# A change to a kernel

A Trainium2 kernel in Tile. Each change is traced through the code before it is run; then its result is given, and at the end why.

## The inputs

From the reference program:

~~~python
D_MODEL = 1024
BATCH = 1
SEQ = 1024
DEPTH = 1
DEC_BATCH = 1
DEC_SEQ = 32
PAST_LEN = 256
CHUNK = 64
GLA_HEADS = 4
GLA_DK = 64
GLA_DV = 128
GLA_LR = 16
GLA_GATE_TAU = 16.0
GDN_HEADS = 4
GDN_DK = 128
GDN_DV = 128
CONV_W = 4
GLA_QK = GLA_HEADS * GLA_DK
GLA_V = GLA_HEADS * GLA_DV
GDN_QK = GDN_HEADS * GDN_DK
GDN_V = GDN_HEADS * GDN_DV
GDN_QKV = 2 * GDN_QK + GDN_V
D_MIX = GLA_V + GDN_V
IN_SIZES = (GLA_QK, GLA_QK, GLA_V, GLA_LR, GLA_V, GDN_QKV, GDN_HEADS, GDN_HEADS, GDN_V)
N_IN = GLA_QK * 2 + GLA_V * 2 + GLA_LR + GDN_QKV + 2 * GDN_HEADS + GDN_V
PEER_HEADS = 8
PEER_QDIM = 256
PEER_HALF = PEER_QDIM // 2
N_KEYS = 128
N_EXPERTS = N_KEYS * N_KEYS
PEER_TOPK = 16
PEER_BLOCK = 256
NORM_EPS = 1e-6
kernel_name = "hymba_gla_gdn_peer_stream_step"
_drawn_inputs = setup_inputs
def setup_inputs(seed: int = 0) -> dict:
    key = jax.random.key(seed)
    ks = jax.random.split(key, 24)
    f32 = jnp.float32
    nrm = lambda k, shape, scale: jax.random.normal(k, shape, f32) * scale
    dt = jnp.exp(jax.random.uniform(ks[12], (DEPTH, GDN_HEADS), f32, math.log(1e-3), math.log(1e-1)))
    return {
        "x_prompt": nrm(ks[0], (BATCH, SEQ, D_MODEL), 1.0),
        "x_sample": nrm(ks[1], (DEC_BATCH, DEC_SEQ, D_MODEL), 1.0),
        "state_gla": nrm(ks[2], (DEPTH, DEC_BATCH, GLA_HEADS, GLA_DK, GLA_DV), 0.1),
        "state_gdn": nrm(ks[3], (DEPTH, DEC_BATCH, GDN_HEADS, GDN_DK, GDN_DV), 0.1),
        "state_gdn_conv": nrm(ks[4], (DEPTH, DEC_BATCH, CONV_W - 1, GDN_QKV), 1.0),
        "norm_mix_w": 1.0 + nrm(ks[5], (DEPTH, D_MODEL), 0.02),
        "w_in": nrm(ks[6], (DEPTH, D_MODEL, N_IN), D_MODEL ** -0.5),
        "gla_w_gk2": nrm(ks[7], (DEPTH, GLA_LR, GLA_QK), GLA_LR ** -0.5),
        "gla_b_gk": nrm(ks[8], (DEPTH, GLA_QK), 0.1),
        "gla_norm_w": 1.0 + nrm(ks[9], (DEPTH, GLA_DV), 0.02),
        "gdn_conv_w": nrm(ks[10], (DEPTH, CONV_W, GDN_QKV), CONV_W ** -0.5),
        "gdn_a_log": jnp.log(jax.random.uniform(ks[11], (DEPTH, GDN_HEADS), f32, 1.0, 16.0)),
        "gdn_dt_bias": jnp.log(jnp.expm1(dt)),
        "gdn_norm_w": 1.0 + nrm(ks[13], (DEPTH, GDN_DV), 0.02),
        "w_out": nrm(ks[14], (DEPTH, D_MIX, D_MODEL), D_MIX ** -0.5),
        "norm_ffn_w": 1.0 + nrm(ks[15], (DEPTH, D_MODEL), 0.02),
        "peer_wq": nrm(ks[16], (DEPTH, D_MODEL, PEER_HEADS * PEER_QDIM), D_MODEL ** -0.5),
        "peer_k1": nrm(ks[17], (DEPTH, PEER_HEADS, N_KEYS, PEER_HALF), PEER_HALF ** -0.5),
        "peer_k2": nrm(ks[18], (DEPTH, PEER_HEADS, N_KEYS, PEER_HALF), PEER_HALF ** -0.5),
        "peer_u": nrm(ks[19], (DEPTH, N_EXPERTS, D_MODEL), D_MODEL ** -0.5),
        "peer_v": nrm(ks[20], (DEPTH, N_EXPERTS, D_MODEL), D_MODEL ** -0.5),
        "norm_final_w": 1.0 + nrm(ks[21], (D_MODEL,), 0.02),
    }
def setup_inputs(seed=0):
    import zlib
    import numpy as np
    out = dict(_drawn_inputs(seed))
    spreads = {}
    factors = {'gla_norm_w': 6.87,
     'gdn_norm_w': 7.304,
     'norm_ffn_w': 8.0,
     'peer_wq': 4.343,
     'peer_k1': 4.385,
     'peer_k2': 4.439,
     'peer_u': 4.698,
     'peer_v': 4.214,
     'norm_final_w': 2.745}
    for name, (base, spread) in spreads.items():
        noise = np.random.default_rng([zlib.crc32(name.encode()), seed]).standard_normal(out[name].shape)
        drawn = base * np.exp(spread * noise) if base else spread * noise
        out[name] = __import__('jax').numpy.asarray(drawn.astype(out[name].dtype))
    for name, factor in factors.items():
        out[name] = (out[name] * factor).astype(out[name].dtype)
    return out
~~~

## The kernel

This version passes the check below. Parts that the changes do not touch are left out, as marked.

~~~python
from contextlib import ExitStack
from itertools import chain
import numpy as np
import concourse.bass as bass
import concourse.tile as tile
from concourse import mybir
from concourse._compat import with_exitstack
from concourse.masks import make_identity
F32 = mybir.dt.float32
F32R = mybir.dt.float32r
I32 = mybir.dt.int32
U32 = mybir.dt.uint32
U8 = mybir.dt.uint8
U16 = mybir.dt.uint16
BF16 = mybir.dt.bfloat16
AF = mybir.ActivationFunctionType
ALU = mybir.AluOpType
AX = mybir.AxisListType
P = 128
D = 1024
KB = D // P
SEQ = 1024
DEC = 32
NT = SEQ // P
NTOK = SEQ + DEC
TILES = list(range(NT)) + ["S"]
EPS = 1e-6
NEG = -3.0e38
TOPK = 16
NCAND = 50
LENS = [16, 8, 5, 4, 3, 2, 2, 2]
OFFS = [0, 16, 24, 29, 33, 36, 38, 40, 42, 43, 44, 45, 46, 47, 48, 49]
PROJ = [[0, 1, "S"], [2, 3, 4], [5, 6, 7]]
GROUPS = [[0], [1, "S"], [2, 3], [4, 5], [6, 7]]
DENSE = [2, 3, 4, 5, "S"]
HALVES = [9, 8]
CB = 4
BY_SLOT = [1, 6, 7]
POOLED = [0, 1, 6, 7]
OB = 2
SB = {"s_w2k_128": 9, "s_w1k_256": 4, "s_w1k_64": 6, "s_qh": 2}
COMING = {1: [0, 1], 2: [2, 3]}
CP = 2
BGN = [0, 0, 14, 14, 14, 14, 14, 14, 14]
GMN = 1
GORD = [2, 3, "S", 4, 5]
GN = 3
WB = 2
WS = 0
UB = 3
VB = 5
NG = NT + 1 - len(DENSE)
WDB = 3
EARLY = [0]
SHARED = []
SH = 4
SP0 = 2
W2 = 10
TM = 4
GT = 32
def bc(ap, shape):
    return ap.to_broadcast(shape)
@with_exitstack
def layer_kernel(ctx: ExitStack, tc: tile.TileContext, A: dict):
    nc = tc.nc
    mm = nc.tensor.matmul
    const = ctx.enter_context(tc.tile_pool(name="const", bufs=1))
    dram = ctx.enter_context(tc.tile_pool(name="dram", bufs=1, space=bass.MemoryType.DRAM))
    psum = ctx.enter_context(tc.tile_pool(name="psum", bufs=1, space=bass.MemoryType.PSUM))
    gs = ctx.enter_context(tc.tile_pool(name="gs", bufs=1, side="right"))
    rctx = ExitStack()
    rt = rctx.enter_context(tc.tile_pool(name="rt", bufs=1))
    mctx = ExitStack()
    mc = mctx.enter_context(tc.tile_pool(name="mc", bufs=1))
    mx = mctx.enter_context(tc.tile_pool(name="mx", bufs=1))
    nbank = [0]
    def bank(name, stream=None):
        if stream is None:
            nbank[0] += 1
            stream = ("rt", "gla", "rt", "gla", "gdA", "gdB")[nbank[0] % 6]
        return psum.tile([P, 512], F32, name=name, tag=stream, bufs=1 if stream in ("gdA", "gdB") else 2)
    def mixer_tables():
        tc.keep_in_program_order(nc.scalar.preload_act_table_set("natural_log_exp_and_others"))
    mixer_tables()
    ident = const.tile([P, P], F32, name="ident")
    make_identity(nc, ident)
    ones = const.tile([P, P], F32, name="ones")
    nc.gpsimd.memset(ones, 1.0)
    eps = const.tile([P, 1], F32, name="eps")
    nc.vector.memset(eps, EPS)
    tri = mc.tile([P, P], F32, name="tri")
# ... lines 92 to 94 left out
    stc = mc.tile([P, P], F32, name="stc")
# ... lines 96 to 98 left out
    iota128 = const.tile([P, P], F32, name="iota128")
    nc.gpsimd.iota(iota128, pattern=[[1, P]], base=0, channel_multiplier=0,
                   allow_small_or_imprecise_dtypes=True)
    offs = const.tile([P, 15], F32, name="offs")
    for q in range(15):
        nc.gpsimd.memset(offs[:, q:q + 1], float(OFFS[q + 1]))
    noffs = const.tile([P, 15], F32, name="noffs")
    nc.vector.tensor_scalar(noffs, offs, -1.0, 1.0, op0=ALU.mult, op1=ALU.add)
    def row_bcast(name, src, n, pool):
        t = pool.tile([P, n], F32, name=name)
        nc.sync.dma_start(t, bass.AP(tensor=src.tensor, offset=src.offset, ap=[[0, P], [1, n]]))
        return t
    def ntok(t):
        return DEC if t == "S" else P
    xres, h2d, xdram = {}, {}, {}
    MD = sum(ntok(t) for t in DENSE)
    dcol = {t: i * P for i, t in enumerate(DENSE)}
    h2Td = dram.tile([P, KB, MD], F32, name="h2Td")
    where, d_sm, d_qk, d_cv, d_tm = {}, [], [], [], []
    for g, ts in enumerate(PROJ):
        for i, t in enumerate(ts):
            where[t] = g, i
        n = i * P + ntok(t)
        d_sm.append(dram.tile([64, n], F32, name=f"d_sm{g}"))
        d_qk.append(dram.tile([P, 4, n], F32, name=f"d_qk{g}"))
        d_cv.append(dram.tile([P, 12, n], F32, name=f"d_cv{g}"))
        d_tm.append(dram.tile([3, n, 512], F32, name=f"d_tm{g}"))
    gd = dram.tile([P, P // CB, MD // GT, CB * GT], F32, name="gd")
    def rms_scale(x, n, pool):
        ss = pool.tile([P, 1], F32, name="rs_ss", bufs=3)
        if pool.name == "rt":
            junk = rt.tile([P, D], BF16, name="rs_junk", tag="T")
        elif pool.name == "dv":
            junk = dn.tile([P, D], BF16, name="rs_junk", tag="w", bufs=2)
        else:
            junk = gp.tile([P, D], F32, name="rs_junk", tag="vg", bufs=VB)
        nc.scalar.activation(junk[:n], x, AF.Square, accum_out=ss[:n])
        return inverse_rms(ss, n, pool)
    def inverse_rms(ss, n, pool):
        r = pool.tile([P, 1], F32, name="rs_r", bufs=3)
        nc.scalar.activation(r[:n], ss[:n], AF.Ln, bias=eps[:n], scale=1.0 / D)
        nc.scalar.activation(r[:n], r[:n], AF.Exp, scale=-0.5)
        return r
    def transpose_rows(dst, off, src, n, halves=(0, 1), stream=None):
        for half in halves:
            p = bank("ptr", stream)
            for j in range(4):
                b = (half * 4 + j if len(halves) == 2 else j) * P
                nc.tensor.transpose(p[:, j * P:j * P + n], src[:n, b:b + P],
                                    ident[:n, :n])
            nc.scalar.copy(dst[:, half * 4:half * 4 + 4, off:off + n],
                           p.rearrange("p (j t) -> p j t", j=4)[:, :, :n])
    def col(t):
        return SEQ if t == "S" else t * P
    def split(hi, lo, x):
        nc.scalar.copy(hi, x)
        nc.vector.tensor_tensor(lo, x, hi.bitcast(F32), op=ALU.subtract)
        return hi, lo
    def mm3(out, a, b, first, last, **kw):
        mm(out, a[0], b[0], start=first, stop=False, **kw)
        mm(out, a[1], b[0], start=False, stop=False, **kw)
        mm(out, a[0], b[1], start=False, stop=last, **kw)
    aA, egA, nrA = [], [], []
    for g, ts in enumerate(PROJ):
        aA.append(mc.tile([P, len(ts), 4], F32, name=f"aA{g}"))
        egA.append(mc.tile([P, len(ts), 12], F32, name=f"egA{g}"))
        nrA.append(mc.tile([P, len(ts), 20], F32, name=f"nrA{g}"))
    def pieces(g):
        ts = PROJ[g]
        nf = sum(t != "S" for t in ts)
        return [(0, nf, P)] + [(nf, nf + 1, DEC)] * (nf < len(ts))
    def frame_gates(g, p1, smT, dtb, nexa):
        ni = len(PROJ[g])
        a, eg = aA[g], egA[g]
        sm = p1.tile([P, ni, 8], F32, name="sm")
# ... lines 174 to 176 left out
        for i0, i1, n in pieces(g):
            for i in range(i0, i1):
                nc.tensor.transpose(p[:n, i * 64:(i + 1) * 64], smT[:64, i * P:i * P + n], ident[:64, :64])
            nc.scalar.copy(sm[:n, i0:i1, :],
                           p[:n, 64 * i0:64 * i1].rearrange("p (i c) -> p i c", c=64)[:, :, 36:44])
        S3 = [P, ni, 4]
        x = p1.tile(S3, F32, name="gx")
        nc.vector.tensor_tensor(x, sm[:, :, 0:4], bc(dtb[:, None, :], S3), op=ALU.add)
        e = p1.tile(S3, F32, name="ge")
        nc.vector.scalar_tensor_tensor(e, x, -1.0, x, op0=ALU.mult, op1=ALU.min)
        nc.scalar.activation(e, e, AF.Exp)
        ib = p1.tile(S3, F32, name="ib")
        nc.scalar.activation(ib, sm[:, :, 4:8], AF.Exp, scale=-1.0)
        nc.scalar.activation(e, e, AF.Ln, bias=ones[:, 0:1])
        nc.vector.scalar_tensor_tensor(e, x, 0.0, e, op0=ALU.max, op1=ALU.add)
# ... lines 192 to 202 left out
    def frame_norms(g, p1, ss, ib):
        ni = len(PROJ[g])
        nr = nrA[g]
        for i0, i1, n in pieces(g):
            nc.vector.tensor_scalar(ss[:n, i0:i1], ss[:n, i0:i1], EPS, None, op0=ALU.add)
        ln = p1.tile([P, ni, 8], F32, name="lnn")
        nc.scalar.activation(ln, ss, AF.Ln)
        nc.scalar.activation(nr[:, :, 0:4], ln[:, :, 0:4], AF.Exp, scale=-0.5)
        nc.scalar.activation(nr[:, :, 8:12], ln[:, :, 4:8], AF.Exp, scale=0.5)
        nc.vector.tensor_scalar(nr[:, :, 0:4], nr[:, :, 0:4], 128 ** -0.5, None, op0=ALU.mult)
        nc.vector.tensor_tensor(nr[:, :, 4:8], nr[:, :, 0:4], nr[:, :, 0:4], op=ALU.mult)
# ... lines 214 to 217 left out
    def project(g):
        tiles = PROJ[g]
        ni = len(tiles)
        N = (ni - 1) * P + ntok(tiles[-1])
        first, last = g == 0, g == len(PROJ) - 1
        sample = tiles[-1] == "S"
        streams = ("pv", "pv", "gla", "gla", "rt", "gdA", "gdB") if first else ("pv",)
        turn = [0]
        def pbank(name):
            turn[0] += 1
            return bank(name, streams[turn[0] % len(streams)])
        xin = []
        for t in tiles:
            x = rt.tile([P, D], F32, name="x", tag="xr", bufs=2)
            nc.sync.dma_start(x[:ntok(t)], A["xs"] if t == "S" else A["xp"][t * P:(t + 1) * P, :])
            xin.append(x)
            if t == tiles[0]:
                nmix = rt.tile([P, D], F32, name="nmix", tag="wqb", bufs=4)
                nc.sync.dma_start(nmix, bass.AP(tensor=A["nmix"].tensor, offset=A["nmix"].offset, ap=[[0, P], [1, D]]))
        hh = p1.tile([P, KB, 3 * P], F32R, name="hh")
        hl = p1.tile([P, KB, 3 * P], F32R, name="hl")
        def chunk(src):
            w = p1.tile(list(src.shape), F32, name="w", bufs=WS) if WS else rt.tile(list(src.shape), F32, name="w", tag="wqb", bufs=4)
            nc.sync.dma_start(w, src)
            wh = p1.tile(list(src.shape), F32R, name="wh", tag="wh", bufs=WB)
            wl = p1.tile(list(src.shape), F32R, name="wl", tag="wl", bufs=WB)
            return split(wh, wl, w)
        for i, t in enumerate(tiles):
            n, x = ntok(t), xin[i]
            ss = p1.tile([P, 1], F32, name="ss", bufs=2)
            junk = rt.tile([P, D], BF16, name="rs_junk", tag="T")
            nc.scalar.activation(junk[:n], x[:n], AF.Square, accum_out=ss[:n])
            nc.scalar.activation(ss[:n], ss[:n], AF.Ln, bias=eps[:n], scale=1.0 / D)
            nc.scalar.activation(ss[:n], ss[:n], AF.Exp, scale=-0.5)
            nc.vector.scalar_tensor_tensor(x[:n], x[:n], ss[:n], nmix[:n], op0=ALU.mult, op1=ALU.mult)
            for half in range(2):
                p = pbank("ptr")
                for j in range(4):
                    b = (half * 4 + j) * P
                    nc.tensor.transpose(p[:, j * P:j * P + n], x[:n, b:b + P], ident[:n, :n])
                ks = slice(half * 4, half * 4 + 4)
                split(hh[:, ks, i * P:i * P + n], hl[:, ks, i * P:i * P + n],
                      p.rearrange("p (j t) -> p j t", j=4)[:, :, :n])
            yield None
        def by_channel(src):
            p = pbank("pcm")
            for kh in range(2):
                w = chunk(src[kh])
                for a, b in ((w[0], hh), (w[0], hl), (w[1], hh)):
                    for k in range(4):
                        mm(p[:, :N], a[:, k], b[:, kh * 4 + k, :N], start=b is hh and a is w[0] and kh + k == 0,
                           stop=a is w[1] and kh * 4 + k == KB - 1)
            return p
        def row_tile():
            return p1.tile([P, 3 * P], F32, name="row", bufs=2)
        if first:
            cw = pk["cw"] = p1.tile([P, 12, 4], F32, name="cw")
            nc.sync.dma_start(cw, A["convw"])
            pk["gw"] = p1.tile([P, 2, P], F32, name="gw")
            for i, nm in enumerate(("glanw", "gdnnw")):
                nc.sync.dma_start(pk["gw"][:, i, :],
                                    bass.AP(tensor=A[nm].tensor, offset=A[nm].offset, ap=[[0, P], [1, P]]))
            pk["hist"] = p1.tile([P, 12, 3], F32, name="hist")
            nc.vector.memset(pk["hist"], 0.0)
            pk["tails"] = p1.tile([P, 12, 3], F32, name="tails")
            nc.sync.dma_start(pk["tails"], A["sconv"])
            pk["dtb"] = row_bcast("dtb", A["dtb"], 4, p1)
            nexa = pk["nexa"] = row_bcast("nexa", A["alog"], 4, p1)
            nc.scalar.activation(nexa, nexa, AF.Exp)
            nc.vector.tensor_scalar(nexa, nexa, -1.0, None, op0=ALU.mult)
        cw, gw, hist, tails = pk["cw"], pk["gw"], pk["hist"], pk["tails"]
        p = by_channel(A["win_s"])
        row = row_tile()
        nc.scalar.copy(row[:64, :N], p[:64, :N])
        nc.sync.dma_start(d_sm[g], row[:64, :N])
        ib = frame_gates(g, p1, row, pk["dtb"], pk["nexa"])
        yield None
        ss = p1.tile([P, ni, 8], F32, name="ssn")
        if sample:
            nc.vector.memset(ss, 1.0)
        sqs = []
        def norms():
            b, sq = sqs.pop(0)
            pn = bank("pn", "rt")
            for i, t in enumerate(tiles):
                n, o = ntok(t), i * P + (3 if t == "S" else 0)
                mm(pn[:n, i:i + 1], sq[:, o:o + n], ones[:, 0:1], start=True, stop=True)
            for i0, i1, n in pieces(g):
                nc.scalar.copy(ss[:n, i0:i1, b], pn[:n, i0:i1])
            if b == 7:
                frame_norms(g, p1, ss, ib)
        for u in range(16):
            p = by_channel(A["win_c"][u])
            if len(sqs) > (0 if u < 12 else -1) and sqs:
                norms()
            if u < 4:
                row = row_tile()
                nc.scalar.activation(row[:, :N], p[:, :N], AF.Copy, scale=0.125 if u < 2 else 1.0)
                nc.sync.dma_start(d_qk[g][:, u, :], row[:, :N])
                yield None
                continue
            b = u - 4
            nf = N - DEC if sample else N
            L = N + 3 if sample else N
            ci = p1.tile([P, 3 * P + 3], F32, name="ci", bufs=1)
            nc.vector.tensor_copy(ci[:, 0:3], hist[:, b, :])
            nc.scalar.copy(ci[:, 3:3 + nf], p[:, :nf])
            nc.vector.tensor_copy(hist[:, b, :], ci[:, nf:nf + 3])
            if sample:
                nc.vector.tensor_copy(ci[:, nf + 3:nf + 6], tails[:, b, :])
                nc.scalar.copy(ci[:, nf + 6:L + 3], p[:, nf:N])
                nc.vector.tensor_copy(tails[:, b, :], ci[:, L:L + 3])
            row = row_tile()
            nc.scalar.activation(row[:, :L], ci[:, 0:L], AF.Copy, scale=cw[:, b, 0:1])
            for i in range(1, 4):
                nc.vector.scalar_tensor_tensor(row[:, :L], ci[:, i:i + L], cw[:, b, i:i + 1], row[:, :L],
                                               op0=ALU.mult, op1=ALU.add)
            nc.scalar.activation(row[:, :L], row[:, :L], AF.Silu)
            mixer_tables()
            if b < 8:
                sq = p1.tile([P, 3 * P], F32, name="sq", bufs=1)
                nc.scalar.activation(sq[:, :L], row[:, :L], AF.Square)
                sqs.append((b, sq))
            nc.sync.dma_start(d_cv[g][:, b, 0:nf], row[:, 0:nf])
            if sample:
                nc.sync.dma_start(d_cv[g][:, b, nf:], row[:, nf + 3:L])
            yield None
        for u in range(6):
            c, hf = divmod(u, 2)
            acc = [pbank("ptm") for _ in range((ni + 1) // 2)]
            ps = [acc[i // 2][:, (i % 2) * 256:(i % 2) * 256 + 256] for i in range(ni)]
            for kh in range(4):
                w = chunk(A["win_t"][u, kh])
                for ws, hs in ((w[0], (hh, hl)), (w[1], (hh,))):
                    for i, t in enumerate(tiles):
                        n = ntok(t)
                        for k in range(2):
                            for h in hs:
                                mm(ps[i][:n], h[:, kh * 2 + k, i * P:i * P + n], ws[:, k],
                                   start=kh == 0 and k == 0 and ws is w[0] and h is hh and i % 2 == 0,
                                   stop=ws is w[1] and kh * 2 + k == KB - 1, skip_group_check=True)
                yield None
            os = []
            for i, t in enumerate(tiles):
                n = ntok(t)
                o = p1.tile([P, 256], F32, name="o", bufs=OB)
                nc.scalar.activation(o[:n], ps[i][:n], AF.Silu if c else AF.Copy)
                os.append(o)
            if c:
                mixer_tables()
# ... lines 368 to 378 left out
    def inputs(t):
        n = ntok(t)
        g, c0 = where[t][0], where[t][1] * P
        sml = mtile(t, [64, n], "sml", bufs=2)
        nc.sync.dma_start(sml, d_sm[g][:, c0:c0 + n])
        nc.vector.memset(sml[32:33], 1.0)
        qk = mtile(t, [P, 4, n], "qk", bufs=2)
        nc.sync.dma_start(qk, d_qk[g][:, :, c0:c0 + n])
        cv = mtile(t, [P, 12, n], "cv", bufs=2)
        nc.sync.dma_start(cv, d_cv[g][:, :, c0:c0 + n])
        mixT[t] = rt.tile([P, KB, n], F32, name="mixT", tag="mixS" if t == "S" else "mixT", bufs=1 if t == "S" else 3)
        return gdn_free(t, cv), gla(t, qk, sml[:33])
    def by_token(t, c):
        n = ntok(t)
        g, c0 = where[t][0], where[t][1] * P
        x = mx.tile([P, 512], F32, name=f"tm{c}", tag="tm", bufs=TM)
        nc.sync.dma_start(x[:n], d_tm[g][c, c0:c0 + n, :])
        return x
    def mtile(t, shape, name, tag=None, bufs=1):
        if t != "S":
            return mx.tile(shape, F32, name=name, tag=tag or name, bufs=bufs)
        tag = "s_" + (f"{tag}_{int(np.prod(shape[1:]))}" if tag in ("w1k", "w2k") else name)
        return sp.tile(shape, F32, name=name, tag=tag, bufs=SB.get(tag, 1))
    def out_proj(tiles):
        for t in tiles:
            xres[t] = rt.tile([P, D], F32, name="xr", bufs=2)
            nc.sync.dma_start(xres[t][:ntok(t)], A["xs"] if t == "S" else A["xp"][t * P:(t + 1) * P, :])
        for half in range(8):
            w = rt.tile([P, KB, P], F32, name="wch", tag="wqb", bufs=4)
            nc.sync.dma_start(w, A["wout"][half])
            for t in tiles:
                n = ntok(t)
                p = bank("pwo", "rt")
                for kb in range(KB):
                    mm(p[:n, :P], mixT[t][:, kb, :], w[:, kb, :], start=(kb == 0), stop=(kb == KB - 1))
                xs = xres[t][:n, half * P:(half + 1) * P]
                nc.vector.tensor_tensor(xs, xs, p[:n, :P], op=ALU.add)
            yield None
        for t in tiles:
            n = ntok(t)
            xdram[t] = dram.tile([n, D], F32, name=f"xd_{t}")
            nc.sync.dma_start(xdram[t], xres[t][:n])
    def route(tiles):
        offs = {}
        N = 0
# ... lines 424 to 426 left out
        h2T = rt.tile([P, KB, N], F32, name="h2T", bufs=1)
        nffn = rt.tile([P, D], F32, name="nffn", tag="wqb", bufs=4)
        nc.sync.dma_start(nffn, bass.AP(tensor=A["nffn"].tensor, offset=A["nffn"].offset, ap=[[0, P], [1, D]]))
        for t in tiles:
# ... lines 431 to 437 left out
            else:
                h2d[t] = dram.tile([n, D], F32, name=f"h2d_{t}")
                nc.sync.dma_start(h2d[t], h2[:n])
        vt = {t: rt.tile([P, 16, 16], F32, name="vt", bufs=2) for t in tiles}
        it = {t: rt.tile([P, 16, 16], U16, name="it", bufs=2) for t in tiles}
        for b in range(16):
            w = rt.tile([P, KB + 1, P], F32, name="wqb", tag="wqb", bufs=4)
            nc.sync.dma_start(w, A["wq"][b])
            p = bank("pq", "rt")
            for kb in range(KB):
                mm(p[:, :N], w[:, kb, :], h2T[:, kb, :], start=(kb == 0), stop=(kb == KB - 1))
            qb = rt.tile([P, N], F32, name="qb", bufs=2)
            nc.scalar.copy(qb, p[:, :N])
            ps = bank("psc", "rt")
            for i, t in enumerate(tiles):
                n = ntok(t)
                mm(ps[:n, i * P:(i + 1) * P], qb[:, offs[t]:offs[t] + n], w[:, KB, :], start=True, stop=True)
            for i, t in enumerate(tiles):
                n = ntok(t)
                sc = rt.tile([P, P], F32, name="sc", bufs=2)
                nc.scalar.copy(sc[:n], ps[:n, i * P:(i + 1) * P])
                sc2 = rt.tile([P, P], F32, name="sc2", bufs=2)
# ... lines 460 to 470 left out
    def routing(tiles):
        yield from out_proj(tiles)
        yield from route(tiles)
    def gla(t, qk, glrT):
# ... lines 475 to 477 left out
        if t == "S":
            S = mtile(t, [P, 2, P], "s1_S", tag="w1k", bufs=8)
            nc.sync.dma_start(S, A["sgla"].rearrange("(c two) d e -> (two d) c e", two=2))
        else:
            S = S1["P"]
# ... lines 483 to 494 left out
        G = mtile(t, [P, 2, n], "G", tag="w1k", bufs=8)
# ... lines 496 to 509 left out
        att = mtile(t, [P, 4, n], "att", tag="att", bufs=1)
        nc.vector.memset(att, 0.0)
        for lv in range(-1, n.bit_length() - 1):
            if lv < 0:
                qh, kh = qk[:, 0:2], qk[:, 2:4]
            else:
                s = 1 << lv
                E = mtile(t, [P, 2, n], "E", tag="w1k", bufs=8)
# ... lines 518 to 524 left out
                kh = mtile(t, [P, 2, n], "kh", tag="w1k", bufs=8)
# ... lines 526 to 551 left out
        mix = head_norm(n, oh, None, g1, sp.tile([P, 512], F32, name="s_mix") if t == "S" else None)
# ... lines 553 to 563 left out
        transpose_rows(mixT[t], 0, mix, n, halves=[0], stream=st)
    def head_norm(n, o, rq, gate, mix=None):
        which = "A" if rq is None else "B"
        if mix is None:
            mix = mx.tile([P, 512], F32, name="mix")
        ss = mx.tile([P, 4], F32, name="hn_ss" + which, bufs=1)
        junk = mx.tile([P, P], F32, name="hn_junk" + which)
# ... lines 571 to 583 left out
    def gdn_free(t, cv):
# ... lines 585 to 602 left out
        LT = mtile(t, [P, 4, n], "LT", tag="w2k", bufs=W2)
# ... lines 604 to 610 left out
        QK = mtile(t, [P, 4, n], "QK", tag="w2k", bufs=W2)
        nc.vector.tensor_tensor(QK[:n], pq[:n, :4 * n].rearrange("p (h t) -> p h t", h=4), dec[:n], op=ALU.mult)
        def v3(p):
            return p[:n, :4 * n].rearrange("p (h t) -> p h t", h=4)
        X = mtile(t, [P, 4, n], "X", tag="w2k", bufs=W2)
        XT = mtile(t, [P, 4, n], "XT", tag="w2k", bufs=W2)
        idb = bc(ident[:n, None, :n], [n, 4, n])
        nlv = n.bit_length() - 1
        for lv in range(nlv):
            if lv == 0:
                ML = mtile(t, [P, 4, n], "ML", tag="w2k", bufs=W2)
# ... lines 622 to 635 left out
            def blk(x, half):
                return x.rearrange("p (b x) -> p b x", x=2 * s)[:, :, half * s:(half + 1) * s]
            def upd(x, p, half):
                xv = x[:n].rearrange("p h (b x) -> p (h b) x", x=2 * s)[:, :, half * s:(half + 1) * s]
                nc.vector.tensor_tensor(xv, xv, p[:n, :2 * n].rearrange("p (c x) -> p c x", x=s), op=ALU.subtract)
# ... lines 641 to 654 left out
    def gdn_state(t):
        n = ntok(t)
        if t == "S":
            S = mx.tile([P, 4, P], F32, name="s2_S", tag="w2k", bufs=W2)
            nc.sync.dma_start(S, A["sgdn"].rearrange("h d e -> d h e"))
        else:
            S = S2["P"]
# ... lines 662 to 668 left out
        kt = mx.tile(H4, F32, name="kt", tag="w2k", bufs=W2)
# ... lines 670 to 674 left out
        vy = mx.tile(H4, F32, name="vy", tag="w2k", bufs=W2)
# ... lines 676 to 686 left out
        py = bank("py", "gdB")
        for h in range(4):
            mm(py[:n, h * P:(h + 1) * P], XT[:n, h, :], ry[:n, h, :], start=True, stop=True)
        z = mx.tile(H4, F32, name="z", tag="w2k", bufs=W2)
        nc.vector.tensor_tensor(z[:n], py[:n].rearrange("p (h d) -> p h d", h=4), bc(nbr2[:n, :, None], [n, 4, P]),
                                op=ALU.mult)
        zd = mx.tile(H4, F32, name="zd", tag="w2k", bufs=W2)
# ... lines 694 to 698 left out
        o = mx.tile([P, 512], F32, name="od", tag="w2k", bufs=W2)
# ... lines 700 to 719 left out
        transpose_rows(mixT[t], 0, o, n, halves=[1], stream="gdB")
    def select(t, vt, it, h0=0, h1=8):
        n, H = ntok(t), h1 - h0
        hs = slice(h0, h1)
        v4 = vt.rearrange("p (h two) k -> p h two k", two=2)[:n, hs]
        i4 = it.rearrange("p (h two) k -> p h two k", two=2)[:n, hs]
        ca = rt.tile([P, 8, NCAND], F32, name="ca")
# ... lines 727 to 731 left out
        scv = rt.tile([P, 8, 16], F32, name="scv")
        pos = rt.tile([P, 8, 16], U16, name="pos")
        yield None
        for h in range(H):
            ca2 = rt.tile([P, NCAND], F32, name="ca2", bufs=2)
# ... lines 737 to 744 left out
        posf = rt.tile([P, 8, 16], F32, name="posf")[:n, :H]
        nc.vector.tensor_copy(posf, pos[:n, :H])
        S3 = [n, H, 16]
        M = rt.tile([P, 15, P], U8, name="M")[:n, :, :H * 16]
# ... lines 749 to 752 left out
        if h0 == 0:
            pool = rt if t in DENSE else gs
            picked[t] = [rt.tile([P, P], U16, name="i1", bufs=len(DENSE)), rt.tile([P, P], U16, name="i2", bufs=len(DENSE)),
                         pool.tile([P, P], F32, name="gate", bufs=len(DENSE) if t in DENSE else NG)]
        i1, i2, g3 = [x.rearrange("p (h k) -> p h k", h=8)[:n, hs] for x in picked[t][:3]]
        nc.scalar.copy(i1, bc(i4[:, :, 0, 0:1], S3))
        base = rt.tile([P, 8, 16], F32, name="base")[:n, :H]
# ... lines 760 to 766 left out
        nc.vector.tensor_tensor(base, posf, base, op=ALU.subtract)
        q2 = rt.tile([P, 8, 16], U16, name="q2")[:n, :H]
        nc.vector.scalar_tensor_tensor(q2, posf, float(OFFS[8]), base, op0=ALU.is_lt, op1=ALU.mult)
        T = rt.tile([P, 8, 16, 8], U16, name="T")[:n, :H]
        nc.scalar.copy(T, bc(i4[:, :, 1, None, 0:8], [n, H, 16, 8]))
        for w in (8, 4, 2, 1):
            bit = rt.tile([P, 8, 16], U16, name="bit", bufs=2)[:n, :H]
# ... lines 774 to 782 left out
        gsum = rt.tile([P, 8], F32, name="gsum")[:n, :H]
# ... lines 784 to 789 left out
    def selecting(wait=False):
        while chosen or (wait and running[0]):
            if chosen:
                yield from select(*chosen.pop(0))
            else:
                yield None
    def mark_end():
        running[0] = False
        yield None
    def gate_matrix(t):
        i1, i2, gate = sel[t]
        n = ntok(t)
        ff = gx.tile([P, 2, P], F32, name="ff")
# ... lines 803 to 807 left out
        fw = gx.tile([P, 3, P], F32, name="gmf")
        nc.scalar.copy(fw[:, :, :n], p[:, :3 * n].rearrange("p (a t) -> p a t", a=3))
        f1, f2, gT = [fw[:, i, :] for i in range(3)]
        for ch in range(n // GT):
            st = gx.tile([P, P, GT], F32, name="gst", bufs=2)
            for q in range(GT // 4):
                t0 = ch * GT + q * 4
                Aq = gx.tile([P, 4, P], F32, name="gA", tag="gab", bufs=6)
                Bq = gx.tile([P, 4, P], F32, name="gB", tag="gab", bufs=6)
# ... lines 817 to 829 left out
    def dense_in():
        M = MD
        hl = dn.tile([P, KB, M], F32R, name="hl")
        hh = dn.tile([P, KB, M], F32R, name="hh")
        hp = []
        for kb in range(KB):
            hx = dn.tile([P, M], F32, name="hx", tag="w", bufs=2)
            nc.sync.dma_start(hx, h2Td[:, kb, :])
            hp.append(split(hh[:, kb, :], hl[:, kb, :], hx))
        return hp
    def dense(hp):
        M = MD
        MF = M - DEC
        DQ = D // 4
        whole = DENSE[:-1]
        acc = [dv.tile([P, D], F32, name=f"acc{t}") for t in whole]
        accS = dv.tile([P, DQ], F32, name="accS")
        pS = bank("pS", "gdB")
        vrows = A["v"].rearrange("(a b) d -> b a d", b=P)
        for j in range(P // CB):
            G = dv.tile([P, M // GT, CB, GT], F32, name="G", bufs=2)
# ... lines 851 to 853 left out
            for b in range(CB):
                blk = j * CB + b
                ux = dv.tile([P, KB, P], F32, name="ux", tag="vx", bufs=4)
                nc.sync.dma_start(ux, A["ut"][blk])
                uh = dv.tile([P, KB, P], F32R, name="uh", bufs=2)
                ul = dv.tile([P, KB, P], F32R, name="ul", bufs=2)
                u = split(uh, ul, ux)
                w = dn.tile([P, M], F32, name="w", bufs=2)
# ... lines 862 to 876 left out
                wh = dv.tile([P, MF], F32R, name="wh", bufs=CB)
                wl = dv.tile([P, MF], F32R, name="wl", bufs=CB)
                ws.append(split(wh, wl, w[:, :MF]))
                vx = dv.tile([P, D], F32, name="vx", tag="vx", bufs=4)
                nc.sync.dma_start(vx, vrows[blk])
                vh = dv.tile([P, D], F32R, name="vh", bufs=CB)
                vl = dv.tile([P, D], F32R, name="vl", bufs=CB)
# ... lines 884 to 900 left out
        nf = dv.tile([P, D], F32, name="nfD", tag="vx", bufs=4)
        load_nfin(nf)
        def whole_norm(ti):
            final_norm(acc[ti], dv, nf)
            nc.sync.dma_start(A["yp"][whole[ti] * P:(whole[ti] + 1) * P, :], acc[ti])
        def short_norm():
            sq = dn.tile([P, 2, P], F32, name="sq", tag="w", bufs=2)
            nc.vector.tensor_tensor(accS, accS, pS[:, :DQ], op=ALU.add)
            ss = dv.tile([P, 1], F32, name="rs_ss", bufs=3)
# ... lines 910 to 917 left out
            nfS = dn.tile([P, DQ], F32, name="nfS", tag="w", bufs=2)
# ... lines 919 to 928 left out
    def load_nfin(dst):
        nc.sync.dma_start(dst, bass.AP(tensor=A["nfin"].tensor, offset=A["nfin"].offset, ap=[[0, P], [1, D]]))
    def final_norm(x, pool, nf):
        r = rms_scale(x, P, pool)
        nc.vector.scalar_tensor_tensor(x, x, r, nf, op0=ALU.mult, op1=ALU.mult)
    def idx_of(ap):
        return bass.IndirectOffsetOnAxis(ap=ap, axis=0)
    def row_numbers(t, hs):
        if hs.start == 0:
            picked[t] += [rt.tile([P, P], F32, name="ef"), gs.tile([P, P], I32, name="ei", bufs=NG)]
        i1, i2, _, ef, ei = [x[:, hs.start * 16:hs.stop * 16] for x in picked[t]]
        nc.vector.scalar_tensor_tensor(ef, i1, 128.0, i2, op0=ALU.mult, op1=ALU.add)
        nc.vector.tensor_copy(ei, ef)
    def prepare_rows(t):
        _, _, gate, ef, ei = picked[t]
        if t in BY_SLOT:
            return ei, None, gate
        eiT = gs.tile([P, P], I32, name="eiT", bufs=NG - len(BY_SLOT))
        pe = bank("pe", "rt")
        nc.tensor.transpose(pe[:, :P], ef, ident)
        nc.vector.tensor_copy(eiT, pe[:, :P])
        return ei, eiT, gate
    def u_phase(t, ei, eiT, gate):
        act = gs.tile([P, P], F32, name="act", bufs=2)
        h2 = ge.tile([P, D], F32, name="h2", bufs=1)
        nc.sync.dma_start(h2, h2d[t])
        yield None
        for k in range(P):
            e = t == 0 or k % 4 < 3
            g = (ge if e else gp).tile([P, D], F32, name="ug", bufs=UB if e else 1)
# ... lines 959 to 966 left out
        with tc.high_priority():
# ... lines 968 to 972 left out
            if t not in BY_SLOT:
                wT = gs.tile([P, P], F32, name="wT", bufs=2)
# ... lines 975 to 978 left out
    def v_phase(t):
# ... lines 980 to 982 left out
        for r in range(32):
            wd = gp.tile([P, 4, 32], F32, name="wd", bufs=WDB)
# ... lines 985 to 987 left out
            for c in range(4):
                tok = c * 32 + r
                g = gp.tile([P, D], F32, name="vg", bufs=VB)
# ... lines 991 to 999 left out
        x = gp.tile([P, D], F32, name="xf", tag="vg", bufs=VB)
# ... lines 1001 to 1004 left out
        nf = gp.tile([P, D], F32, name="nf", tag="vg", bufs=VB)
# ... lines 1006 to 1008 left out
    def v_slots(t, more):
        _, _, ei, act = ready[t]
        x = gp.tile([P, D], F32, name="xf", tag="vg", bufs=VB)
        nc.sync.dma_start(x, xdram[t])
        for k in range(P):
            if more and k % 8 >= 4:
                g = ge.tile([P, D], F32, name="ug", bufs=UB) if k % 8 < 7 else gp.tile([P, D], F32, name="ug", bufs=1)
            else:
                g = gp.tile([P, D], F32, name="vg", bufs=VB)
            nc.gpsimd.indirect_dma_start(out=g, out_offset=None, in_=A["v"], in_offset=idx_of(ei[:, k:k + 1]))
            if t in SHARED and k % SH == SH - 1:
                nc.scalar.activation(g, g, AF.Copy, scale=act[:, k:k + 1])
                if k == SH - 1:
                    y = g
# ... lines 1023 to 1029 left out
        nf = gp.tile([P, D], F32, name="nf", tag="vg", bufs=VB)
        load_nfin(nf)
        final_norm(x, gp, nf)
        nc.sync.dma_start(A["yp"][t * P:(t + 1) * P, :], x)
    def urgent(gen):
        while True:
            with tc.high_priority():
                if next(gen, 0) == 0:
                    return
            yield None
    def some(gen, n, pace=1):
        while n is None or n > 0:
            for _ in range(pace):
                if next(gen, 0) == 0:
                    return
            n = n and n - 1
            yield None
    def values(t, more):
        return v_slots(t, more) if t in BY_SLOT else urgent(v_phase(t))
    def weave(*gens):
        gens = [g for g in gens if g is not None]
        while gens:
            for g in list(gens):
                if next(g, 0) == 0:
                    gens.remove(g)
    ready = {}
    p1ctx = ExitStack()
    p1 = p1ctx.enter_context(tc.tile_pool(name="p1", bufs=1))
    spctx = ExitStack()
    sp = spctx.enter_context(tc.tile_pool(name="sp", bufs=1, side="right"))
    weave(project(0))
    lmt = mc.tile([P, 7, P], BF16, name="lmt")
    lm0 = mc.tile([P, P], F32, name="lm0")
    lmw = mc.tile([P, P], F32, name="lmw", tag="eps2")
    lmu = mc.tile([P, 8, P], U8, name="lmu")
    nc.gpsimd.memset(lmt, 1.0)
    for i in range(7):
        s = 1 << i
        nb = P // (2 * s)
        lm = lm0 if i == 0 else lmw
        nc.gpsimd.memset(lm, 1.0)
        for dst, pats in ((lm, (([[-2 * s, nb], [0, 2], [0, s]], 0, 1),
                                ([[2 * s, nb], [0, 2], [0, s]], s - 1, -1),
                                ([[0, nb], [1, 2], [0, s]], -1, 0))),
                          (lmt[:, i, :], (([[-2 * s, nb], [0, 2], [0, s]], -s, 1),
                                          ([[2 * s, nb], [0, 2], [0, s]], 2 * s - 1, -1),
                                          ([[0, nb], [-1, 2], [0, s]], 0, 0)))):
            v = dst.rearrange("p (n h s) -> p n h s", n=nb, h=2)
            for pat, base, cm in pats:
                nc.gpsimd.affine_select(out=v, in_=v, pattern=pat, base=base, channel_multiplier=cm,
# ... lines 1080 to 1082 left out
    gk2 = mc.tile([33, 256], F32, name="gk2")
# ... lines 1084 to 1087 left out
    S1["P"] = mc.tile([P, 2, P], F32, name="s1_P")
    S2["P"] = mc.tile([P, 4, P], F32, name="s2_P")
    nc.gpsimd.memset(S1["P"], 0.0)
    nc.gpsimd.memset(S2["P"], 0.0)
    sel, picked, mixT = {}, {}, {}
    gdn_pending = {}
    behind, chosen = iter(()), []
    coming = {k: project(g) for g, ks in COMING.items() for k in ks[:1]}
    for g, ks in COMING.items():
        for k in ks[1:]:
            coming[k] = coming[ks[0]]
    for k in range(NT + 1):
        parts = [selecting(), some(behind, BGN[k])]
        if k in coming:
            last = coming[k] is not coming.get(k + 1)
            parts.append(some(coming[k], None if last else 13, 1 if not last else CP))
        if k:
            parts.append(gdn_state(k - 1) if k != 2 else chain(gdn_state(1), gdn_state("S")))
        if k == 0:
            free_s, gla_s = inputs("S")
        if k < NT:
            parts += inputs(k)
        if k < 2:
            parts.append((free_s, gla_s)[k])
        weave(*parts)
        if k == 2:
            spctx.close()
            ge = ctx.enter_context(tc.tile_pool(name="ge", bufs=1, side="right", reuse_waits="tile"))
        if k in coming and last and k + 1 not in coming:
            p1ctx.close()
            gp = ctx.enter_context(tc.tile_pool(name="gp", bufs=1, side="right", reuse_waits="tile"))
        for g in GROUPS:
            if k and max(t for t in g if t != "S") == k - 1:
                if g is GROUPS[0]:
                    with tc.high_priority():
                        weave(routing(g))
                        weave(selecting())
                else:
                    behind = chain(behind, routing(g))
    nc.sync.dma_start(A["o_gla_p"].rearrange("(c two) d e -> (two d) c e", two=2), S1["P"])
    nc.sync.dma_start(A["o_gdn_p"].rearrange("h d e -> d h e"), S2["P"])
    mctx.close()
    gx = rctx.enter_context(tc.tile_pool(name="gx", bufs=1, reuse_waits="tile"))
    dn = ctx.enter_context(tc.tile_pool(name="dn", bufs=1, side="right", reuse_waits="tile"))
    running = [True]
    gms = chain(*(gate_matrix(t) for t in GORD[:GN]))
    weave(selecting(True), chain(behind, mark_end()), some(gms, None, GMN))
    weave(selecting(), chain(gms, *(gate_matrix(t) for t in GORD[GN:])))
    hp = dense_in()
    rctx.close()
    dv = ctx.enter_context(tc.tile_pool(name="dv", bufs=1, reuse_waits="tile"))
    dense(hp)
    prev = None
    for t in [t for g in GROUPS for t in g if t not in DENSE]:
        weave(values(prev, False) if prev is not None else None, u_phase(t, *sel[t]))
        prev = t
    weave(values(prev, True))
OUTS = dict(yp=(SEQ, D), ys=(DEC, D), o_gla_p=(4, 64, 128), o_gdn_p=(4, 128, 128), o_conv_p=(128, 12, 3),
            o_gla_s=(4, 64, 128), o_gdn_s=(4, 128, 128), o_conv_s=(128, 12, 3))
def prepare(x_prompt, x_sample, state_gla, state_gdn, state_gdn_conv, norm_mix_w, w_in, gla_w_gk2, gla_b_gk,
# ... lines 1148 to 1151 left out
    gq, gk, gv, glr, gg, dqkv, da, db, dz = [w[:, a:b] for a, b in zip(edges[:-1], edges[1:])]
    def rows(m):
        return m.reshape(KB, P, m.shape[1]).transpose(1, 0, 2)
    wc = np.concatenate([gq, gk, dqkv, gv, gg, dz], 1)
    wsm = np.zeros((D, P), w.dtype)
    wsm[:, 0:16], wsm[:, 36:40], wsm[:, 40:44] = glr, da, db
    def parts(m, k):
        return rows(m).reshape(P, KB // k, k, m.shape[1]).transpose(1, 0, 2, 3)
    win_c = np.stack([parts(wc[:, i:i + P], 4) for i in range(0, 2048, P)])
    win_t = np.stack([parts(wc[:, i:i + 256], 2) for i in range(2048, 3584, 256)])
    wo = np.asarray(w_out)[0]
    wqm = np.asarray(peer_wq)[0]
    k1, k2 = np.asarray(peer_k1)[0], np.asarray(peer_k2)[0]
    k12 = np.stack([k1, k2], 1).reshape(16, P, P).transpose(2, 0, 1)
    return dict(
# ... lines 1167 to 1169 left out
        nmix=np.asarray(norm_mix_w), nffn=np.asarray(norm_ffn_w), nfin=np.asarray(norm_final_w)[None],
        win_c=win_c, win_t=win_t, win_s=parts(wsm, 4),
        gk2=np.asarray(gla_w_gk2)[0], bgk=np.asarray(gla_b_gk), glanw=np.asarray(gla_norm_w),
        gdnnw=np.asarray(gdn_norm_w), convw=np.asarray(gdn_conv_w)[0].reshape(4, 12, P).transpose(2, 1, 0),
        alog=np.asarray(gdn_a_log), dtb=np.asarray(gdn_dt_bias),
        wout=np.stack([rows(wo[:, i:i + P]) for i in range(0, D, P)]),
        wq=np.stack([np.concatenate([rows(wqm[:, b * P:(b + 1) * P]), k12[:, b:b + 1]], 1) for b in range(16)]),
        ut=np.asarray(peer_u)[0].reshape(P, P, KB, P).transpose(1, 3, 2, 0),
        u=np.asarray(peer_u)[0], v=np.asarray(peer_v)[0])
def kernel(**inputs):
# ... lines 1180 to 1183 left out
    for name, a in prepare(**inputs).items():
        a = np.ascontiguousarray(a)
        arrays[name] = a
        A[name] = nc.dram_tensor(name, a.shape, mybir.dt.from_np(a.dtype), kind="ExternalInput").ap()
    for name, shape in OUTS.items():
        A[name] = nc.dram_tensor(name, shape, F32, kind="ExternalOutput").ap()
# ... lines 1190 to 1192 left out
    def conv(a):
        return np.ascontiguousarray(a.transpose(2, 1, 0)).reshape(1, 1, 3, 1536)
# ... lines 1195 to 1197 left out
~~~

## The check

Each version is built for the chip and then run in the instruction-level simulator with its race detector on. The run must end, and the outputs must be finite and agree with the reference within bounds. A version can fail by a data race, a semaphore race, a deadlock, NaN or inf, wrong values, a read of memory that it has not written, or a refusal by the build. The simulator fills memory that was never written with NaN and refuses most reads of bytes that still belong to an earlier tile. Tile gives a tile its slot at its first write; tiles of one tag take their slots in the order in which the code first writes them, while other ready work may be reordered; a deadlock over slots is found when the kernel is built.

## Change 1, to the kernel above

~~~diff
--- before.py
+++ after.py
@@ -30,7 +30,7 @@
 NCAND = 50
 LENS = [16, 8, 5, 4, 3, 2, 2, 2]
 OFFS = [0, 16, 24, 29, 33, 36, 38, 40, 42, 43, 44, 45, 46, 47, 48, 49]
-PROJ = [[0, 1, "S"], [2, 3, 4], [5, 6, 7]]
+PROJ = [[0], [1, 2, "S"], [3, 4, 5], [6, 7]]
 GROUPS = [[0], [1, "S"], [2, 3], [4, 5], [6, 7]]
 DENSE = [2, 3, 4, 5, "S"]
 HALVES = [9, 8]
@@ -39,7 +39,8 @@
 POOLED = [0, 1, 6, 7]
 OB = 2
 SB = {"s_w2k_128": 9, "s_w1k_256": 4, "s_w1k_64": 6, "s_qh": 2}
-COMING = {1: [0, 1], 2: [2, 3]}
+COMING = {1: [0], 2: [1, 2], 3: [3, 4]}
+SCALL = 1
 CP = 2
 BGN = [0, 0, 14, 14, 14, 14, 14, 14, 14]
 GMN = 1
@@ -234,9 +235,15 @@
             if t == tiles[0]:
                 nmix = rt.tile([P, D], F32, name="nmix", tag="wqb", bufs=4)
                 nc.sync.dma_start(nmix, bass.AP(tensor=A["nmix"].tensor, offset=A["nmix"].offset, ap=[[0, P], [1, D]]))
-        hh = p1.tile([P, KB, 3 * P], F32R, name="hh")
-        hl = p1.tile([P, KB, 3 * P], F32R, name="hl")
+        if first:
+            hs = [p1.tile([P, KB, P], F32, name="h", tag="hh")]
+        else:
+            hs = [p1.tile([P, KB, 3 * P], F32R, name=nm) for nm in ("hh", "hl")]
         def chunk(src):
+            if first:
+                w = p1.tile(list(src.shape), F32, name="w", tag=("wh", "wl")[turn[0] % 2], bufs=WB)
+                nc.sync.dma_start(w, src)
+                return w,
             w = p1.tile(list(src.shape), F32, name="w", bufs=WS) if WS else rt.tile(list(src.shape), F32, name="w", tag="wqb", bufs=4)
             nc.sync.dma_start(w, src)
             wh = p1.tile(list(src.shape), F32R, name="wh", tag="wh", bufs=WB)
@@ -256,17 +263,20 @@
                     b = (half * 4 + j) * P
                     nc.tensor.transpose(p[:, j * P:j * P + n], x[:n, b:b + P], ident[:n, :n])
                 ks = slice(half * 4, half * 4 + 4)
-                split(hh[:, ks, i * P:i * P + n], hl[:, ks, i * P:i * P + n],
-                      p.rearrange("p (j t) -> p j t", j=4)[:, :, :n])
+                p = p.rearrange("p (j t) -> p j t", j=4)[:, :, :n]
+                if first:
+                    nc.scalar.copy(hs[0][:, ks], p)
+                else:
+                    split(*[h[:, ks, i * P:i * P + n] for h in hs], p)
             yield None
         def by_channel(src):
             p = pbank("pcm")
             for kh in range(2):
                 w = chunk(src[kh])
-                for a, b in ((w[0], hh), (w[0], hl), (w[1], hh)):
+                for a, b in [(w[0], h) for h in hs] + [(x, hs[0]) for x in w[1:]]:
                     for k in range(4):
-                        mm(p[:, :N], a[:, k], b[:, kh * 4 + k, :N], start=b is hh and a is w[0] and kh + k == 0,
-                           stop=a is w[1] and kh * 4 + k == KB - 1)
+                        mm(p[:, :N], a[:, k], b[:, kh * 4 + k, :N], start=b is hs[0] and a is w[0] and kh + k == 0,
+                           stop=a is w[-1] and b is hs[0] and kh * 4 + k == KB - 1)
             return p
         def row_tile():
             return p1.tile([P, 3 * P], F32, name="row", bufs=2)
@@ -327,20 +337,27 @@
                 nc.vector.tensor_copy(ci[:, nf + 3:nf + 6], tails[:, b, :])
                 nc.scalar.copy(ci[:, nf + 6:L + 3], p[:, nf:N])
                 nc.vector.tensor_copy(tails[:, b, :], ci[:, L:L + 3])
-            row = row_tile()
-            nc.scalar.activation(row[:, :L], ci[:, 0:L], AF.Copy, scale=cw[:, b, 0:1])
+            nb = 3 if first else 1
+            if b % nb == 0:
+                rows = row_tile()[:, :nb * L].rearrange("p (b x) -> p b x", b=nb)
+            row = rows[:, b % nb]
+            nc.scalar.activation(row, ci[:, 0:L], AF.Copy, scale=cw[:, b, 0:1])
             for i in range(1, 4):
-                nc.vector.scalar_tensor_tensor(row[:, :L], ci[:, i:i + L], cw[:, b, i:i + 1], row[:, :L],
+                nc.vector.scalar_tensor_tensor(row, ci[:, i:i + L], cw[:, b, i:i + 1], row,
                                                op0=ALU.mult, op1=ALU.add)
-            nc.scalar.activation(row[:, :L], row[:, :L], AF.Silu)
+            if b % nb < nb - 1:
+                yield None
+                continue
+            nc.scalar.activation(rows, rows, AF.Silu)
             mixer_tables()
+            b -= nb - 1
             if b < 8:
-                sq = p1.tile([P, 3 * P], F32, name="sq", bufs=1)
-                nc.scalar.activation(sq[:, :L], row[:, :L], AF.Square)
-                sqs.append((b, sq))
-            nc.sync.dma_start(d_cv[g][:, b, 0:nf], row[:, 0:nf])
+                sq = p1.tile([P, 3 * P], F32, name="sq", bufs=1)[:, :nb * L].rearrange("p (b x) -> p b x", b=nb)
+                nc.scalar.activation(sq, rows, AF.Square)
+                sqs.extend((b + i, sq[:, i]) for i in range(min(nb, 8 - b)))
+            nc.sync.dma_start(d_cv[g][:, b:b + nb, 0:nf], rows[:, :, 0:nf])
             if sample:
-                nc.sync.dma_start(d_cv[g][:, b, nf:], row[:, nf + 3:L])
+                nc.sync.dma_start(d_cv[g][:, b:b + nb, nf:], rows[:, :, nf + 3:L])
             yield None
         for u in range(6):
             c, hf = divmod(u, 2)
@@ -348,14 +365,14 @@
             ps = [acc[i // 2][:, (i % 2) * 256:(i % 2) * 256 + 256] for i in range(ni)]
             for kh in range(4):
                 w = chunk(A["win_t"][u, kh])
-                for ws, hs in ((w[0], (hh, hl)), (w[1], (hh,))):
+                for ws, hw in [(w[0], hs)] + [(x, hs[:1]) for x in w[1:]]:
                     for i, t in enumerate(tiles):
                         n = ntok(t)
                         for k in range(2):
-                            for h in hs:
+                            for h in hw:
                                 mm(ps[i][:n], h[:, kh * 2 + k, i * P:i * P + n], ws[:, k],
-                                   start=kh == 0 and k == 0 and ws is w[0] and h is hh and i % 2 == 0,
-                                   stop=ws is w[1] and kh * 2 + k == KB - 1, skip_group_check=True)
+                                   start=kh == 0 and k == 0 and ws is w[0] and h is hs[0] and i % 2 == 0,
+                                   stop=ws is w[-1] and kh * 2 + k == KB - 1, skip_group_check=True)
                 yield None
             os = []
             for i, t in enumerate(tiles):
@@ -1102,15 +1119,13 @@
             last = coming[k] is not coming.get(k + 1)
             parts.append(some(coming[k], None if last else 13, 1 if not last else CP))
         if k:
-            parts.append(gdn_state(k - 1) if k != 2 else chain(gdn_state(1), gdn_state("S")))
-        if k == 0:
-            free_s, gla_s = inputs("S")
+            parts.append(gdn_state(k - 1) if k != SCALL + 1 else chain(gdn_state(k - 1), gdn_state("S")))
         if k < NT:
             parts += inputs(k)
-        if k < 2:
-            parts.append((free_s, gla_s)[k])
+        if k == SCALL:
+            parts += inputs("S")
         weave(*parts)
-        if k == 2:
+        if k == SCALL + 1:
             spctx.close()
             ge = ctx.enter_context(tc.tile_pool(name="ge", bufs=1, side="right", reuse_waits="tile"))
         if k in coming and last and k + 1 not in coming:
~~~

### Trace

1. Hunks, in order.
 - `PROJ` becomes four groups, `[0]`, `[1,2,"S"]`, `[3,4,5]`, `[6,7]`. This resizes `d_sm`, `d_qk`, `d_cv`, `d_tm`, `aA`, `egA`, `nrA`, and changes `where`.
 - `COMING = {1:[0], 2:[1,2], 3:[3,4]}` and `SCALL = 1` are set.
 - Group 0 gets one F32 tile under tag `hh`; the others keep F32R `hh` and `hl`.
 - `chunk` for group 0 loads straight into tag `wh` or `wl` (bufs 2) and returns a 1-tuple.
 - The transposed copy, `by_channel` and the `win_t` loop work over lists.
 - The convolution of group 0 packs three blocks in one `row` tile and one `sq` tile.
 - The main loop moves all of `inputs("S")` to k=1, with `gdn_state("S")` at k=2.

2. Group 0 operands. N = 128. `hs[0]` is [P,8,128], filled by `nc.scalar.copy(hs[0][:, ks], p)` for both halves. The `win_c` and `win_t` chunks both hold 512 floats per partition, which fits the `wh`/`wl` slots. Both matmul operands are F32, as in `out_proj`. The default tags of `hh` and `hl` in the comprehension follow `name`, just as `aA.append(mc.tile(..., name=f"aA{g}"))` needs distinct tags with bufs 1.

3. Accumulation flags. In group 0 the list is one pair, so start falls at kh=0,k=0 and stop at kh=1,k=3, where `w[-1]` is `w[0]`. In the others the pairs are (w0,hh), (w0,hl), (w1,hh), as before. In `win_t`, odd i has no start and relies on the start of i-1, which covered the bank with 128 partitions. The Trainium skill's PSUM page says a matmul without `first_mm` overwrites where the bit is clear, so disjoint columns are sound. For `[1,2,"S"]`, S is i=2 and starts its own bank. Closed.

4. Is the packed `row`/`sq` correct? nb=3, L=128, 384 columns, exactly the tile. Blocks 0,1,2 fill rows 0,1,2; at b=2, b becomes 0 and three entries enter `sqs`. Pops come at u=7, 8, 9, and the u=9 pop precedes the next `sq` write in the same trip. The middle batch is written at u=9 and popped at u=10, 11, 12; the last is min(3, 8-6)=2, popped at u=13, 14. b==7 then calls `frame_norms`, with all eight columns of `ss` written. For b=11 it becomes 9 and `d_cv[:, 9:12]` is stored. For nb=1 the old shapes return with a unit dimension. Closed.

5. Sample in group 1: N=288, nf=256, L=291, `ci` width 387. `ci[:, 291:294]` is inside. `hist` carries over from group 0, and `tails` was loaded under `if first`. Lines 174-176 and 368-378, which may treat the sample specially, are left out and are not guessed at.

6. Is every projection finished before its tile is read?
 - k=0: `coming[0]` is project(1), `coming[1]` is project(2), so last is true and project(1) runs to its end. `inputs(1)` and `inputs("S")` at k=1 read finished stores.
 - project(2) runs at k=1 (13 steps) and k=2 (rest); tile 3 is read at k=3.
 - project(3) runs at k=3 (13 steps) and k=4; tile 6 is read at k=6.
 
 `p1ctx.close()` moves to k=4. `sp` closes at k=2, after `gdn_state("S")`. Order holds.

7. What else is woven while project(3) begins? After k=2, k-1 = 1 appends `routing([1,"S"])` to `behind`. So at k=3, `parts` holds `some(behind, 14)` ahead of `some(coming[3], 13, 1)`. Before the change the last projection started at k=2, when `behind` was still empty. This is a new overlap, and both use `rt` tags `xr` (bufs 2) and `wqb` (bufs 4).

8. Tag `xr`. Round 1 at k=3: `out_proj` writes `xres[1]` and `xres["S"]` through `rt.tile([P, D], F32, name="xr", bufs=2)`, which takes both slots. x6 must wait for the release of `xres[1]` or `xres["S"]`. Each of these two tiles is updated in all eight trips of `for half in range(8)` and read by `nc.sync.dma_start(xdram[t], xres[t][:n])`. Question: can `out_proj` finish while x6 waits?

9. Tag `wqb`, first-write order at pace one each:
 - R1: wch0, nmix.
 - R2: wch1.
 - R3: wch2, then the `win_s` chunks sa, sb.
 - R4: wch3, then u0a, u0b.
 - R5: wch4, then u1a, u1b.
 - R6: wch5, and so on to wch7 in R8.
 
 The project side yields once per tile (6 and 7) in R1 and R2, so `win_s` comes in R3 and u=0 in R4.

10. Which of those slots can free without x6?
 - wch0 to wch3: their matmuls read `mixT[1]` and `mixT["S"]`, complete since k=2, so they free.
 - nmix: read by `nc.vector.scalar_tensor_tensor(x[:n], x[:n], ss[:n], nmix[:n], ...)`, which needs x6. Held.
 - sa, sb: `split` moves them into the two `wh` and two `wl` slots (WB=2), so their `wqb` slots free. The matmuls on those wh/wl read `hh`, which comes from the transposes of x6, so both wh slots stay held.
 - u0a: its split needs a third `wh` slot. Held. u0b likewise.

11. Count: nmix, u0a and u0b hold three of four slots. wch4 takes the fourth, is consumed and frees it. u1a then takes it and is stuck behind `wh` too. u1b finds no slot, and wch5 comes after u1b in the tag's order. So wch5 never loads, halves 5 to 7 never run, neither `xres[1]` nor `xres["S"]` is ever released and x6 never loads. The cycle is closed: x6 → xres[1] or xres["S"] → wch5 → u1b → `wqb` slots → `wh` slots → hh → x6.

12. Could an escape exist? `WS = 0` makes non-first chunks use `wqb`, and group 3 is not first. Reordering other ready work does not help, since only order within tags was used. The high priority block covers only `GROUPS[0]`, which finished after k=1. The left-out lines of `route` come after `out_proj` and cannot release `xres` earlier. In the old schedule the x tiles of project(2) were consumed at k=2, so the weights woven with `behind` at k=3 could always drain.

13. Remaining places: PSUM tags still sum to eight banks (pv, gla, rt two each; gdA, gdB one each). `gdn_free("S")` with `gla("S")` uses separate sp tags, w2k and w1k, as far as printed. The space change is small.

14. Weighing: the arithmetic of the new group 0 path holds, and left-out lines give only possible doubts. The slot cycle in steps 8 to 11 rests on printed lines and holds on every schedule that keeps the order within a tag. It would be found when the kernel is built, before any value is computed. A deadlock is the forecast.

Verdict before the run: it deadlocks (chance of passing: 7 in 100).

### Result

The version deadlocked.

~~~text
DeadlockException: Deadlock detected!
Tile x_6438 (needed by I-6439, InstDMACopy from kernel.py::233) is waiting for a slot of tag 'xr' of pool 'rt' (bufs=2); all of that tag's slots are held by xr_6412, xr_6414.
Tile base_10513 (needed by I-10514, InstMemset from kernel.py::777) is waiting for a slot of tag 'base' (without tag= or offset=, a tile's tag is its name) of pool 'rt' (bufs=1); all of that tag's slots are held by base_9885.
Tile ci_7343 (needed by I-7344, InstTensorCopy from kernel.py::333) is waiting for a slot of tag 'ci' (without tag= or offset=, a tile's tag is its name) of pool 'p1' (bufs=1); all of that tag's slots are held by ci_7160.
Tile wch_6811 (needed by I-6812, InstDMACopy from kernel.py::425) is waiting for a slot of tag 'wqb' of pool 'rt' (bufs=4); all of that tag's slots are held by nmix_6440, w_6726, w_6744, wch_6702.
Tile wh_6728 (needed by I-6730, InstTensorCopy from kernel.py::155) is waiting for a slot of tag 'wh' (without tag= or offset=, a tile's tag is its name) of pool 'p1' (bufs=2); all of that tag's slots are held by wh_6609, wh_6627.
Tile att_10697 (needed by I-10698, InstMemset from kernel.py::528) is waiting for a slot of tag 'att' (without tag= or offset=, a tile's tag is its name) of pool 'mx' (bufs=1); all of that tag's slots are held by att_9579.
Tile mixT_7872 (needed by I-9207, InstTensorCopy from kernel.py::150) is waiting for a slot of tag 'mixT' (without tag= or offset=, a tile's tag is its name) of pool 'rt' (bufs=3); all of that tag's slots are held by mixT_2838, mixT_4852, mixT_6411.
Tile pdk_10603 (needed by I-10604, InstMatmult from kernel.py::685) is waiting for a slot of tag 'gdB' of pool 'psum' (bufs=1); all of that tag's slots are held by ptr_10112.
Tile pgo1_10213 (needed by I-10216, InstMatmult from kernel.py::566) is waiting for a slot of tag 'gla' of pool 'psum' (bufs=2); all of that tag's slots are held by pgo0_10212, ptr_9202.
[cut]
~~~

## Trying a fix

Steps 7 to 11 found it: `x_6438` waits on `xr_6412` and `xr_6414`, while `nmix_6440`, `w_6726`, `w_6744` and `wch_6702` block `wch_6811`. The fourth holder differs from step 11. Repair: let project(3) consume its `xr` tiles at k=3 before `out_proj` starts.

~~~diff
--- before.py
+++ after.py
@@ -43,5 +43,5 @@
 SCALL = 1
 CP = 2
-BGN = [0, 0, 14, 14, 14, 14, 14, 14, 14]
+BGN = [0, 0, 14, 0, 28, 14, 14, 14, 14]
 GMN = 1
 GORD = [2, 3, "S", 4, 5]
~~~

With `BGN[3]` zero, x6 and x7 precede `xres[1]` in tag `xr` and drain without routing. The 28 rounds at k=4 keep the old total, so `out_proj` for `[2, 3]` still falls at k=5, where `mixT` of tile 5 needs it. `mixT` of tile 4 now waits for `out_proj` within k=4, which does not need tile 4. A second slot cycle behind left-out lines, or a space overrun, remains the main risk; the patch adds no tile. Chance of passing: 77 in 100.

The patched version passed the check.

The run confirms that tracing `out_proj([1, "S"])` after tile 6 and 7's `x` removes the deadlock, with no second fault. It was not run on a chip. The patch cures the fault for the check and keeps change 1. It moves the 14 rounds of `behind` woven at k=3 to k=4. `x` and `xr` still share two slots, so another `COMING` or `BGN` could bring the cycle back.

## Why change 1 failed

The rule, from the message and the stated slot behaviour: a tile waits until a slot of its tag is released, and first writes within a tag keep code order. A generator that holds every slot of one tag must therefore not need, before it releases one, a slot that comes free only after another generator has got past its wait for that tag. A tile that is merely queued behind the other generator's tiles is safe while the tiles ahead of it in its tag can be first written and enough slots of its tag still come free: the chunks of rounds 2 to 4 got theirs although they come after `nmix_6440`.

Before change 1 the last projection began at k=2, when `behind` was still empty.

On a chip. The build stops while the instructions are being ordered, so no program exists and nothing reaches a chip.

The trace in hindsight. The forecast was right. Steps 8 to 11 decided it, with the cycle through `xr`, `wqb`, `wh` and `hh`.

Step 10, "wch0 to wch3 ... so they free", is false for wch3: by id order wch_6702 is round 4's chunk, and it is still held. A PSUM bank of tag `rt` is a likely reason, which rests on left-out lines.

Step 11, "wch4 takes the fourth", is false: the fourth is held by wch_6702, and wch_6811, the next chunk, is the one that waits. So "is consumed and frees it" and "u1a then takes it" are false too. In `wqb` the load that never comes is wch4, which is `wch_6811`, with the slots held by nmix, u0a, u0b and wch3, one trip earlier than the step's "wch5 → u1b" puts it; half 3, whose wch3 is still held, has not finished either.

The result settles the doubt of step 12 about an escape. Steps 5 and 13 left the unseen lines open; the run of the patched version raises no fault there.

To carry over. When a change moves one generator beside another, list every tag both use and follow in first-write order which tiles are held until the other generator moves on. Follow the chain also through tags that only one of them uses, as `wh` is here.
